# A change to a kernel

A Trainium2 kernel in Tile. Each change is traced through the code before it is run; then its result is given, and at the end why.

## The inputs

From the reference program:

~~~python
D_MODEL = 1024
BATCH = 1
SEQ = 1024
DEPTH = 2
EPS = 1e-6
ROPE_THETA = 10000.0
MASK_VALUE = -1e30
DN_HEADS = 4
DN_DK = 128
DN_DV = 128
DN_CONV = 4
DN_CHUNK = 64
SC_CHANNELS = 512
SC_CONV = 3
HG_HEADS = 4
HG_DK = 128
HG_DV = 128
HG_CHUNK = 64
SWA_PATTERNS = ((128, 1), (512, 4), (2048, 16))
SWA_HEADS = 4
SWA_DH = 128
FFN_HIDDEN = -(-8 * D_MODEL // (3 * 256)) * 256
DN_W = DN_HEADS * DN_DK
DN_VW = DN_HEADS * DN_DV
AB_SPLITS = (2 * DN_W + DN_VW, DN_VW, DN_HEADS, DN_HEADS, SC_CHANNELS, SC_CHANNELS, SC_CHANNELS)
AB_IN = sum(AB_SPLITS)
AB_OUT = DN_VW + SC_CHANNELS
HG_W = HG_HEADS * HG_DK
HG_VW = HG_HEADS * HG_DV
SWA_W = len(SWA_PATTERNS) * SWA_HEADS * SWA_DH
CD_SPLITS = (HG_W, HG_W, HG_VW, HG_VW, SWA_W, SWA_W, SWA_W)
CD_IN = sum(CD_SPLITS)
CD_OUT = HG_VW + SWA_HEADS * SWA_DH
N_EVEN = (DEPTH + 1) // 2
N_ODD = DEPTH // 2
kernel_name = 'hybrid_deltanet_shortconv_hgrn2_dilated_swa'
_drawn_inputs = setup_inputs
def setup_inputs(seed: int = 0) -> dict:
    key = jax.random.key(seed)
    keys = iter(jax.random.split(key, 24))
    f32 = jnp.float32
    def dense(shape, fan_in):
        return jax.random.normal(next(keys), shape, f32) * (fan_in ** -0.5)
    def gain(shape):
        return 1.0 + 0.02 * jax.random.normal(next(keys), shape, f32)
    x = jax.random.normal(next(keys), (BATCH, SEQ, D_MODEL), f32)
    norm_mix_g = gain((DEPTH, D_MODEL))
    norm_ffn_g = gain((DEPTH, D_MODEL))
    norm_final_g = gain((D_MODEL,))
    ab_w_in = dense((N_EVEN, D_MODEL, AB_IN), D_MODEL)
    dn_conv_w = dense((N_EVEN, DN_CONV, 2 * DN_W + DN_VW), DN_CONV)
    dn_a_log = jnp.log(jax.random.uniform(next(keys), (N_EVEN, DN_HEADS), f32, 1.0, 16.0))
    dt = jnp.exp(jax.random.uniform(next(keys), (N_EVEN, DN_HEADS), f32, math.log(1e-3), math.log(1e-1)))
    dn_dt_bias = dt + jnp.log(-jnp.expm1(-dt))
    dn_norm_g = gain((N_EVEN, DN_DV))
    sc_conv_w = dense((N_EVEN, SC_CONV, SC_CHANNELS), SC_CONV)
    ab_w_out = dense((N_EVEN, AB_OUT, D_MODEL), AB_OUT)
    cd_w_in = dense((N_ODD, D_MODEL, CD_IN), D_MODEL)
    hg_lower_bounds = 0.1 * jax.random.normal(next(keys), (N_ODD, HG_W), f32)
    hg_norm_g = gain((N_ODD, HG_DV))
    cd_w_out = dense((N_ODD, CD_OUT, D_MODEL), CD_OUT)
    ffn_w_gate = dense((DEPTH, D_MODEL, FFN_HIDDEN), D_MODEL)
    ffn_w_up = dense((DEPTH, D_MODEL, FFN_HIDDEN), D_MODEL)
    ffn_w_down = dense((DEPTH, FFN_HIDDEN, D_MODEL), FFN_HIDDEN)
    return {'x': x, 'norm_mix_g': norm_mix_g, 'norm_ffn_g': norm_ffn_g, 'norm_final_g': norm_final_g,
            'ab_w_in': ab_w_in, 'dn_conv_w': dn_conv_w, 'dn_a_log': dn_a_log, 'dn_dt_bias': dn_dt_bias,
            'dn_norm_g': dn_norm_g, 'sc_conv_w': sc_conv_w, 'ab_w_out': ab_w_out,
            'cd_w_in': cd_w_in, 'hg_lower_bounds': hg_lower_bounds, 'hg_norm_g': hg_norm_g,
            'cd_w_out': cd_w_out, 'ffn_w_gate': ffn_w_gate, 'ffn_w_up': ffn_w_up, 'ffn_w_down': ffn_w_down}
def setup_inputs(seed=0):
    import zlib
    import numpy as np
    out = dict(_drawn_inputs(seed))
    spreads = {}
    factors = {'norm_ffn_g': 3.262, 'norm_final_g': 2.998, 'dn_norm_g': 7.178, 'hg_norm_g': 8.0}
    for name, (base, spread) in spreads.items():
        noise = np.random.default_rng([zlib.crc32(name.encode()), seed]).standard_normal(out[name].shape)
        drawn = base * np.exp(spread * noise) if base else spread * noise
        out[name] = jnp.asarray(drawn.astype(out[name].dtype))
    for name, factor in factors.items():
        out[name] = (out[name] * factor).astype(out[name].dtype)
    return out
~~~

## The kernel

This version passes the check below. Parts that the changes do not touch are left out, as marked.

~~~python
from contextlib import ExitStack
import numpy as np
import concourse.bass as bass
import concourse.tile as tile
from concourse import mybir
from concourse._compat import with_exitstack
F32 = mybir.dt.float32
F32R = mybir.dt.float32r
I32 = mybir.dt.int32
AF = mybir.ActivationFunctionType
ALU = mybir.AluOpType
PSUM = bass.MemoryType.PSUM
DRAM = bass.MemoryType.DRAM
MULT, ADD, SUB, MAX, MIN = ALU.mult, ALU.add, ALU.subtract, ALU.max, ALU.min
P = 128
T_LEN = 1024
DM = 1024
KT = DM // P
NH = 2
HT = 512
ALL = slice(0, HT)
EPS = 1e-6
NEG = -1e30
NF = 22
# ... lines 25 to 31 stand in the diff
CX = 3 * P + P + 96
def weight_chunks():
    n = [("ab", j) for j in range(16)] + [("abg", j) for j in range(12)] + [("abo", j) for j in range(8)]
    n += [("cd", j) for j in range(52)] + [("cdo", j) for j in range(8)]
    for layer in range(2):
        n += [("g", layer, f) for f in range(NF)] + [("u", layer, f) for f in range(NF)]
    return {k: i for i, k in enumerate(n)}
W_AT = weight_chunks()
@with_exitstack
def hybrid_trunk_kernel(ctx: ExitStack, tc: tile.TileContext, x_t, w_all, w_down, w_ba, vecs, c_f, c_i, c_rope, out):
    nc = tc.nc
    V, S, G, T = nc.vector, nc.scalar, nc.gpsimd, nc.tensor
    dma = nc.sync.dma_start
# ... lines 45 to 55 left out
    dr = ctx.enter_context(pool("dr", space=DRAM))
# ... lines 57 to 69 left out
    def psg():
        return ps.tile([P, HT], F32, tag="g", name="psg", bufs=2)
    def psu():
        return ps.tile([P, HT], F32, tag="u", name="psu", bufs=3)
    def psm():
        return ps.tile([P, HT], F32, tag="m", name="psm", bufs=3)
    def split(hi, lo, src, eng=V):
        S.copy(hi, src)
# ... lines 78 to 80 left out
    def wload(*names):
        us = []
        for n in names:
            us.append(unit())
            raw = ring.tile([P, DM], F32, tag="raw", name="raw", bufs=2)
            dma(raw, w_all[W_AT[n]])
            split(us[-1][:, 0, :], us[-1][:, 1, :], raw)
        return us
    def wk(w, i):
        return tuple(w[i][:, z, :].rearrange("p (k c) -> p k c", k=KT) for z in range(2))
    def mm3(o, terms, first=True, last=True, **kw):
        n = len(terms)
        for i, (lh, ll, rh, rl) in enumerate(terms):
            T.matmul(o, lh, rh, start=first and i == 0, stop=False, **kw)
            T.matmul(o, lh, rl, start=False, stop=False, **kw)
            T.matmul(o, ll, rh, start=False, stop=last and i == n - 1, **kw)
    def hk(hn, z, k):
        return hn[k // KH][z][:, k % KH, :]
    def proj(w, hn, order=range(KT), o=None, first=True, last=True):
        o = psu() if o is None else o
        mm3(o, [(w[0][:, k, :], w[1][:, k, :], hk(hn, 0, k), hk(hn, 1, k)) for k in order], first, last)
        return o
    def quarter(pool_=None, name="hn"):
        p, n = (hnp, 8) if pool_ is None else (pool_, 6)
        return tuple(p.tile([P, KH, HT], F32R, tag="hn", name=name + "hl"[z], bufs=n) for z in range(2))
    hd = [[dr.tile([P, KT, HT], F32, name=f"hd{j}{i}") for i in range(NH)] for j in range(3)]
    cat = [[dr.tile([KT, P, HT], F32, name=f"cat{i}{j}") for j in range(NH)] for i in range(2)]
    class Trunk:
# ... lines 109 to 116 left out
        def begin(self, half, src, ds=range(KT)):
            self.h[half] = [self.hp.tile([P, KH, HT], F32, tag=f"h{half}{i}", name=f"h{half}{i}", bufs=1)
# ... lines 119 to 123 left out
        def at(self, half, d):
            return self.h[half][d // KH][:, d % KH, :]
        def piece(self, half, d, eng=None, cols=ALL, n=None, alone=True):
# ... lines 127 to 136 left out
            if n == KT - 1 and alone:
# ... lines 138 to 140 left out
        def rms(self, half, cols=ALL, between=lambda: None):
# ... lines 142 to 147 left out
            for i, x in enumerate(parts):
                for j in range(n):
                    T.matmul(st[:, j:j + 1], x[:, j * P:(j + 1) * P], onesn, start=i + j == 0,
# ... lines 151 to 157 left out
        def spread(self, r):
            n = r.shape[1]
            pb = psm()[:, 0:n * P]
            for j in range(n):
                T.transpose(pb[:, j * P:(j + 1) * P], r[:, j:j + 1].to_broadcast([P, P]), ident)
            return pb
        def save(self, half, d, dst):
            dma(dst[:, d, :], self.at(half, d))
        def scale(self, half, row, pb, ks=range(KT)):
# ... lines 167 to 169 left out
        def norm(self, half, row, dg=None):
            pb = self.spread(self.rms(half) if dg is None else dg)
            hn = [quarter(), quarter()]
            for k in range(KT):
                self.scale(half, row, pb, (k,))
                split(hk(hn, 0, k), hk(hn, 1, k), self.at(half, k))
            return hn
# ... lines 177 to 179 left out
    def norm_first(tr, row, dg):
        pb = tr.spread(dg)
        b11, b21 = quarter(), quarter()
        for i, q in enumerate((b11, b21)):
            for k in (0, 2):
                tr.scale(0, row, pb, range(i * KH + k, i * KH + k + 2))
                splits(q, tr.h[0][i], ((k, k + 2),))
        return b11, b21
    class Up:
        def __init__(self, layer, left):
            self.layer, self.left, self.n = layer, left, 0
            self.hid = dr.tile([NH, NF, P, HT], F32, name=f"hid{layer}")
            self.ts = dr.tile([4, NF // 2, P, HT], F32, name=f"ts{layer}")
            self.sums_d = dr.tile([4, P, ND], F32, name=f"sd{layer}")
            self.tiles, self.mid, self.blocks, self.block = {}, {}, 0, None
# ... lines 195 to 203 left out
        def take(self):
            self.n += 1
            i = self.n - 9
            return self.right.tile([P, 2, DM], F32R, tag=f"w{i % 6}", name="w", bufs=1) if i >= 0 and i % 6 < 2 else unit()
        def part(self, f, src, left, right, later=None, u=None):
            u = u or self.take()
            c = slice(0 if left else HT, DM)
            if later:
                S.copy(u[:, 0, c], src[:, c])
# ... lines 213 to 216 left out
        def named(self, f, u, left, right):
            v = u.rearrange("p z (k c) -> p z k c", k=KT)
            for i, n in enumerate((left, right)):
                if n:
                    self.units[f][n] = tuple(v[:, z, i * KH:(i + 1) * KH] for z in range(2))
# ... lines 222 to 237 left out
        def prod(self, o, f, name, b, first=True, last=True):
            w = self.units[f][name]
            mm3(o, [(w[0][:, k, :], w[1][:, k, :], b[0][:, k, :], b[1][:, k, :]) for k in range(KH)], first, last,
                skip_group_check=True)
        def p1(self, f, b):
            self.x[f] = psu()
# ... lines 244 to 247 left out
        def snap(self, f):
            g = self.g1[f] = self.gate()
            S.copy(g, self.x[f])
# ... lines 251 to 266 left out
        def p6(self, f, t2):
            self.prod(self.x[f], f, "s2", t2, first=False)
            s = self.u2[f] = self.kept(f < 3, "u2")
            S.copy(s, self.x[f])
        def p7(self, f, t3):
            self.prod(self.x[f], f, "s3", t3, first=False)
        def add22(self, f):
            c = self.c22[f] = self.kept(f >= 3, "c22")
            S.copy(c, self.x[f])
# ... lines 276 to 305 left out
        def combine(self, f):
# ... lines 307 to 316 left out
            for i, x in enumerate((t2, t3, h0)):
                dma(self.ts[i + 1, g], x)
        def block_load(self):
            if self.blocks < ND // SB:
                c = slice(self.blocks * SB, (self.blocks + 1) * SB)
# ... lines 322 to 324 left out
                self.blocks += 1
# ... lines 326 to 338 left out
        def run(self, tr, row, b11, b21, hx, close, left, right):
# ... lines 340 to 343 left out
            with tc.manual_schedule(engines={E.PE, E.DVE, E.Activation, E.Pool, E.SP}):
                self.p7(2, t3)
                for f in range(3, NF - 1):
                    self.pair(f, b11, b21, b22, t1, t2, t3, t4)
                self.last_pair(b11, b21, b22, t1, t2, t3, t4, hx)
            self.combine(NF - 1)
        def pair(self, f, b11, b21, b22, t1, t2, t3, t4):
# ... lines 351 to 389 left out
            self.p5(f, t1, psg())
# ... lines 391 to 394 left out
        def last_pair(self, b11, b21, b22, t1, t2, t3, t4, hx):
            f = NF - 1
            raws = []
# ... lines 398 to 403 left out
            def ask(i, raw):
                n = min(2, NF // 2 - 2 * i)
                raws.append((raw.rearrange("p (f t) -> p f t", f=2)[:, 0:n], n))
                dma(raws[-1][0], self.hid[0, 2 * i:2 * i + n].rearrange("f p t -> p f t"))
            def operand(p=None):
                raw, n = raws.pop(0)
                q = (p or hnp).tile([P, KH, HT], F32R, tag="hn", name="hidq", bufs=6 if p else 8)
# ... lines 411 to 448 left out
            self.p5(f, t1, psg())
# ... lines 450 to 457 left out
            x = self.bank = psu()
            for k in range(NF // 2):
                w, b = self.lead_w[k // 8], self.lead[k // 2]
                c = slice(k % 8 * P, k % 8 * P + P)
                mm3(x, [(w[:, 0, c], w[:, 1, c], b[:, k % 2, :], b[:, 2 + k % 2, :])], k == 0, k == NF // 2 - 1,
                    skip_group_check=True)
            self.end(f, t4, b22)
        def turn(self, tr, row, b11, b21, hx, close, left, right):
            def sub(eng, dst, x, y):
                eng.tensor_tensor(dst, x, y, op=SUB)
            xa = hx.tile([P, 2, DM], F32, tag="hn", name="xa", bufs=6)
            xu = hx.tile([P, 2, DM], F32R, tag="hn", name="xu", bufs=6)
            for i, kind in enumerate("gu"):
# ... lines 471 to 489 left out
            self.p2(0, b21, psg())
            pb = tr.spread(dg)
            self.p1(1, b11)
            self.p2(1, b21, psg())
# ... lines 494 to 498 left out
            lo, hi = slice(0, 2), slice(2, 4)
# ... lines 500 to 502 left out
            def comb(t, dst, x, y, between=lambda: None):
                for c in (lo, hi):
                    sub(V, dst[:, c, :], x[:, c, :], y[:, c, :])
# ... lines 506 to 595 left out
            q = p.tile([P, KH, HT], F32R, tag="hn", name="hidq", bufs=b)
# ... lines 597 to 600 left out
        def add(half, d, o, cols=ALL, done=True):
# ... lines 602 to 684 left out
    def mixer_ab(hn, rb, hp, tr, first, second, close, wba):
# ... lines 686 to 700 left out
        def lead(o, half, carry=None):
# ... lines 702 to 720 left out
        def ba_rows(half, bat):
            for tt in range(4):
                c = half * 32 + tt * 8
                T.matmul(sums[:, c:c + 8], bat[:, tt * P:(tt + 1) * P], sel, start=True, stop=True)
        early = {}
        os3 = [proj(wk(wqk, 0), hn[0]), proj(wk(wqk, 1), hn[0])]
        ob = ba_sum(0)
        r = tr.rms(0)
        os3.append(proj(wk(wvz, 0), hn[0], range(KH), last=False))
        pb = tr.spread(r)
        proj(wk(wvz, 0), hn[0], range(KH, KT), os3[2], first=False)
        second(0)
        S.copy(rb[0], pb)
        for which, o in enumerate(os3):
            early[0, which] = lead(o, 0)
        bat = ba_take(0, ob)
        early[0, 3] = proj(wk(wvz, 1), hn[0])
        ba_rows(0, bat)
        second(1)
        early[1, 0] = proj(wk(wqk, 0), hn[1])
        ob = ba_sum(1)
        second(2)
        early[1, 1] = proj(wk(wqk, 1), hn[1])
# ... lines 744 to 746 left out
        with ExitStack() as es:
# ... lines 748 to 755 left out
            def scalars():
                with ExitStack() as e2:
# ... lines 758 to 781 left out
                    yield
                    o = psm()
                    g2 = sca["g"].rearrange("p c h -> p (c h)")
                    T.matmul(o[:, 0:32], tri, g2, start=True, stop=True)
                    T.matmul(o[:, 32:64], ones, g2, start=True, stop=True)
# ... lines 787 to 789 left out
                    yield
                    o = psm()
                    T.transpose(o[:32, 0:P], sca["gc"].rearrange("p c h -> p (c h)"), ident)
# ... lines 793 to 802 left out
            def z_gate(h, half, w, o=None):
                o = o or proj(w, hn[half])
# ... lines 805 to 811 left out
            def short_conv(tick):
                def ticked(w, half):
                    o = psu()
                    for k in range(KT):
                        proj(w, hn[half], (k,), o, first=k == 0, last=k == KT - 1)
                        if k < KT - 1:
                            tick()
                    return o
                for hh in range(2):
                    wb = wload(("abg", 2 * hh), ("abg", 2 * hh + 1))
                    for i in range(2):
                        h = 2 * hh + i
                        w = wload(("abg", 4 + h), ("abg", 8 + h))
                        cs = fil.tile([P, 2 + T_LEN], F32, tag="cs", name="cs", bufs=1)
                        G.memset(cs[:, 0:2], 0.0)
                        for half in range(NH):
# ... lines 828 to 831 left out
                            tick()
# ... lines 833 to 842 left out
                            tick()
# ... lines 844 to 848 left out
                            tick()
            ea = es.enter_context(ExitStack())
            if True:
# ... lines 852 to 854 left out
                def conv_silu(h, which, w, half, carry, d):
                    xp = early.pop((h * 2 + half, which), None) or proj(w, hn[half])
# ... lines 857 to 872 left out
                def chunk_mats(h, half, kk, v):
# ... lines 874 to 878 left out
                    for i, (src, at0) in enumerate(((kk[:, 0, :], 0), (v, P), (kk[:, 1, :], None))):
                        o = psm()
                        for c in range(4):
                            T.transpose(o[:, c * P:(c + 1) * P], src[:, c * P:(c + 1) * P], ident)
                        if at0 is not None:
                            S.copy(cx[:, :, at0:at0 + P], o.rearrange("p (c d) -> p c d", c=4))
# ... lines 885 to 908 left out
                    for c2 in range(2):
                        o = psg()
                        for i in range(2):
                            c = c2 * 2 + i
                            T.matmul(o[:, i * 256:(i + 1) * 256].rearrange("p (a t) -> p a t", a=2),
# ... lines 914 to 922 left out
                    yield
                    o = psm()
                    for c in range(4):
                        T.transpose(o[:, c * P:(c + 1) * P], nn[:, c, :], ident)
# ... lines 927 to 941 left out
                for u in range(8):
                    h, half = divmod(u, 2)
                    if half == 0:
                        wqk, wvz = first if h == 0 else (wload(("ab", h), ("ab", 4 + h)),
                                                         wload(("ab", 8 + h), ("ab", 12 + h)))
# ... lines 947 to 958 left out
            def inverses():
# ... lines 960 to 974 left out
                with ExitStack() as e2:
# ... lines 976 to 982 left out
                    T.transpose(o[:32, 0:P], sca["bk"].rearrange("p c h -> p (c h)"), ident)
# ... lines 984 to 1013 left out
            def delta(yd, xd, load_al, load_cx):
# ... lines 1015 to 1028 left out
                def level1(c, lv):
                    yt, x64, e0 = yts[c % 2], x64s[c % 2], c * 4
                    for h in range(4):
                        for r in (0, 64):
                            T.matmul(lv[r:r + 32, h * 32:(h + 1) * 32], als[c][r + 32:r + 64, h, r:r + 32],
                                     yd[r + 32:r + 64, e0 + h, :], start=True, stop=True)
                    yield
# ... lines 1036 to 1044 left out
                def level2(c, lv):
                    yt, x64, z1 = yts[c % 2], x64s[c % 2], z1s.pop(c)
                    for h in range(4):
                        for r in (0, 64):
                            T.matmul(lv[r:r + 32, 256 + h * 32:256 + (h + 1) * 32], xd[r:r + 32, c * 4 + h, :],
                                     z1[r:r + 32, h, :], start=True, stop=True)
                    yield
# ... lines 1052 to 1057 left out
                def level3(c, lv):
                    al, yt = als.pop(c), yts[c % 2]
                    for h in range(4):
                        T.matmul(lv[0:64, 256 + h * 64:256 + (h + 1) * 64], al[64:128, h, 0:64],
                                 yt[64:128, h, 64:128], start=True, stop=True)
                    yield
                    z2 = z2s[c] = bp.tile([64, 4, 64], F32, tag="z2", name="z2", bufs=1)
                    S.copy(z2, lv[0:64, 256:512].rearrange("p (h t) -> p h t", h=4))
                    load_al(c + 3)
                def level4(c, lv):
                    yt, x64, z2 = yts[c % 2], x64s[c % 2], z2s.pop(c)
                    for h in range(4):
                        T.matmul(lv[0:64, h * 64:(h + 1) * 64], x64[:, h, :], z2[:, h, :], start=True, stop=True)
                    yield
# ... lines 1072 to 1075 left out
                def given(c):
                    kc, sp_ = kcs.pop(c), sts[c]
                    pk = psm()
                    for h in range(4):
                        T.matmul(pk[:, h * P:(h + 1) * P], kc[:, h, :], sp_[:, h, :], start=True, stop=True)
# ... lines 1081 to 1085 left out
                def values(c):
                    r = rhs.pop(c) if c else cxs[c][:, :, P:2 * P]
                    pu = psm()
                    for h in range(4):
                        T.matmul(pu[:, h * P:(h + 1) * P], ys[c][:, h, :], r[:, h, :], start=True, stop=True)
# ... lines 1091 to 1095 left out
                    S.copy(u, v4(pu))
                    uu[c] = u, u2
                def state(c):
                    cx, sp_, u2 = cxs[c], sts[c], uu[c][1]
                    p2 = psm()
                    for h in range(4):
                        T.matmul(p2[:, h * P:(h + 1) * P], cx[:, h, 0:P], u2[:, h, :], start=True, stop=True)
# ... lines 1103 to 1109 left out
                def outputs(c):
                    cx, sp_, u = cxs[c], sts[c], uu.pop(c)[0]
                    po = psm()
                    for h in range(4):
                        if c:
                            T.matmul(po[:, h * P:(h + 1) * P], cx[:, h, 3 * P:4 * P], sp_[:, h, :],
                                     start=True, stop=False)
                        T.matmul(po[:, h * P:(h + 1) * P], cx[:, h, 2 * P:3 * P], u[:, h, :], start=c == 0, stop=True)
                    load_cx(c + 3)
                    os_ = os_all[c] = bt("os")
                    V.tensor_copy(os_, v4(po))
                    oq = bt("oq", bufs=1)
                    S.activation(oq, v4(po), AF.Square)
                    ss = us[c] = bt("ss", [4])
                    V.tensor_reduce(ss, oq, axis=mybir.AxisListType.X, op=ADD)
                def gated(c):
                    half, cc = divmod(c, 4)
# ... lines 1127 to 1137 left out
                    for h in range(4):
                        T.transpose(o[:, h * P:(h + 1) * P], on[:, h, :], ident)
# ... lines 1140 to 1144 left out
                def levels(*fs):
                    fs = [(f, c) for f, c in fs if 0 <= c < 8]
                    if fs:
                        o = psg()
# ... lines 1149 to 1152 left out
                for c in range(-3, 8):
                    if c >= 1:
# ... lines 1155 to 1157 left out
                        yield 3
                    if c > -3:
# ... lines 1160 to 1162 left out
                        yield 3
# ... lines 1164 to 1168 left out
                    yield 3
                gated(6)
                yield 3
                yield 4
                gated(7)
            def small():
                yield 4
                step(8, 0)
                yield 12
                parts = inverses()
                yield 84
                yield from delta(*parts)
            work, left = small(), [0]
            def tick():
                left[0] -= 1
                if left[0] < 1:
                    left[0] = next(work, 1000)
            with tc.manual_schedule(engines={mybir.EngineType.PE}):
                left[0] = next(work)
                short_conv(tick)
                for _ in work:
# ... lines 1190 to 1196 stand in the diff
        with ExitStack() as es:
            def tl(tag, shape=(HT,), bufs=1):
                return wp.tile([P] + list(shape), F32, tag=tag, name=tag, bufs=bufs)
            def hl(tag, shape=(HT,), bufs=1):
# ... lines 1201 to 1216 stand in the diff
            raw = vec[:, R_LB:R_LB + 4]
            V.tensor_tensor(e, raw, raw, op=SUB)
            S.activation(e, e, AF.Exp)
            V.reciprocal(s2, e)
            V.tensor_tensor(e, e, s2, op=MULT)
            V.tensor_tensor(lb, e, e, op=SUB)
            V.tensor_scalar(omlb, lb, -1.0, 1.0, op0=MULT, op1=ADD)
            rmask = hl("rmask")
            dma(rmask, c_f[:, C_RM:C_END])
# ... lines 1226 to 1246 stand in the diff
                    tick(1)
                    o = proj(wk(w, 1), hn[half])
                    S.activation(q, o, AF.Tanh, scale=0.5)
                    with tc.high_priority(offset=200):
                        V.scalar_tensor_tensor(q, q, 1.0, o, op0=ADD, op1=MULT)
                    tick(1)
            def hgrn(h, half, states):
                b, q = raws[h, half]
                kk = hl("kk", bufs=2)
                t = hl("t", bufs=1)
                S.activation(t, b, AF.Exp, scale=-1.0)
                V.tensor_scalar(b, t, 1.0, None, op0=ADD)
                V.reciprocal(b, b)
                V.scalar_tensor_tensor(kk, t, omlb[:, h:h + 1], b, op0=MULT, op1=MULT)
                S.activation(t, b, AF.Ln, scale=omlb[:, h:h + 1], bias=lb[:, h:h + 1])
                V.tensor_tensor_scan(b, rmask, t, 0.0, op0=MULT, op1=ADD)
                def decayed(bs):
                    n = HT // (2 * bs)
# ... lines 1265 to 1271 stand in the diff
                    if bs > 1:
                        V.tensor_tensor(mb[:, :, 0, :], ref, bb[:, :, 0, :], op=SUB)
                        S.activation(m, m, AF.Exp)
                        V.tensor_tensor(mb[:, :, 0, :], mb[:, :, 0, :], kb[:, :, 0, :], op=MULT)
                    else:
                        S.activation(mb[:, :, 1, :], mb[:, :, 1, :], AF.Exp)
                        G.tensor_copy(mb[:, :, 0, :], kb[:, :, 0, :])
                    V.tensor_tensor(mb[:, :, 1, :], mb[:, :, 1, :], qb[:, :, 1, :], op=MULT)
                    return m
                def blocks(od, a, x):
                    for c in range(4):
                        for r in range(4):
                            z = slice(c * P + r * 32, c * P + (r + 1) * 32)
                            T.matmul(od[r * 32:(r + 1) * 32, c * 32:(c + 1) * 32], a[:, z], x[:, z],
# ... lines 1286 to 1325 stand in the diff
                V.tensor_tensor(q, q, t, op=MULT)
                ebl = hl("ebl", (4,), 2)
                V.tensor_copy(ebl, c4(t)[:, :, P - 1])
# ... lines 1329 to 1354 stand in the diff
                    if c < 3:
                        d = st[:, c, :]
                    else:
                        d = states[h] = carry
                    if before[c] is None:
                        V.tensor_copy(d, oc)
                    else:
                        V.scalar_tensor_tensor(d, before[c], ebl[:, c:c + 1], oc, op0=MULT, op1=ADD)
# ... lines 1363 to 1369 stand in the diff
                                 start=False, stop=True)
                os_ = hl("e4", (4, P), 3)
                V.tensor_copy(os_, c4(po))
                oq = hl("e4", (4, P), 3)
                S.activation(oq, c4(po), AF.Square)
                ss = hl("ss", (4,), 2)
                V.tensor_reduce(ss, oq, axis=mybir.AxisListType.X, op=ADD)
                V.tensor_scalar(ss, ss, 1.0 / P, 4 * EPS, op0=MULT, op1=ADD)
                rr = hl("rr", (4,), 2)
                G.tensor_tensor(rr, ss, mhalf[:, 0:4], op=ALU.pow)
                V.tensor_tensor(os_, os_, rr[:, :, None].to_broadcast([P, 4, P]), op=MULT)
                yield
                yield
                o = psg()
                for c in range(4):
                    T.transpose(o[:, c * P:(c + 1) * P], os_[:, c, :], ident)
                go = hl("e4", (4, P), 3)
                V.tensor_scalar(go, c4(o), vec[:, R_HGG:R_HGG + 1], 0.5, op0=MULT, op1=MULT)
                dma(scr_g[half, h].rearrange("p (c t) -> p c t", c=4), go)
                yield
            def hgrn_gates():
                ws = [wload(("cd", 12 + 2 * i), ("cd", 13 + 2 * i)) for i in range(2)]
                for half in range(NH):
                    for h in range(4):
                        oc = hl("e4", bufs=3)
                        dma(oc, scr_g[half, h])
                        xg = hl("e4", bufs=3)
                        S.activation(xg, proj(wk(ws[h // 2], h % 2), hn[half]), AF.Tanh, scale=0.5)
                        V.scalar_tensor_tensor(xg, xg, 1.0, oc, op0=ADD, op1=MULT)
                        dma(catd[half][h], xg)
                        yield
            def in_order(p, half, ap):
                if p == 0:
                    return ap[:, half * HT:(half + 1) * HT]
# ... lines 1404 to 1411 stand in the diff
                    mm3(o, [(hk(hn[tt // 4], 0, k)[:, t], hk(hn[tt // 4], 1, k)[:, t], v[k // 2][:, 0, k % 2],
                             v[k // 2][:, 1, k % 2]) for k in ks], ks[0] == 0, ks[-1] == KT - 1)
                def put(tt, o):
                    vs = tl("sw", bufs=2)
                    S.copy(vs, o)
                    dma(scr_v[p, tt * P:(tt + 1) * P, :], vs)
                for tts in ((0, 1, 2), (3,), (4,), (5, 6, 7)):
                    os_ = [psu() for _ in tts]
                    for ks in ((range(0, 2), range(2, 4), range(4, 6), range(6, 8)) if len(tts) > 1 else (range(KT),)):
                        for tt, o in zip(tts, os_):
                            part(o, tt, ks)
                        tick(0.75 if len(tts) > 1 else 1)
                    for tt, o in zip(tts, os_):
                        put(tt, o)
            def swa_qk(h, p, tick):
                w = wload(("cd", 16 + p * 4 + h), ("cd", 28 + p * 4 + h))
                r = (None, 4, 16)[p]
                qk = [tl("q", (T_LEN,), 2), tl("k", (T_LEN,), 2)]
                for half in range(NH):
                    s = slice(half * HT, (half + 1) * HT)
                    for i, z in enumerate(qk):
                        o = proj(wk(w, i), hn[half])
                        sw = tl("sw", bufs=2)
                        S.copy(sw[0:64], o[64:128])
                        S.copy(sw[64:128], o[0:64])
# ... lines 1437 to 1442 left out
                        tick(1)
                return qk
            def values(h, p):
                vp = tl("vp", (8, P), 2)
                sv = scr_v[p][:, h * P:(h + 1) * P]
# ... lines 1448 to 1461 left out
            class Attend:
                def __init__(self, h, p, q, k, vp):
                    self.h, self.p, self.q, self.k, self.vp = h, p, q, k, vp
                    self.tiles = [1 + ((p == 0 and j > 0) or (p == 1 and j % 2 == 1)) for j in range(8)]
                    self.sc, self.pt, self.po = {}, {}, None
                    self.st = tl("stat", (8, 2), 3)
                def blocks(self, n):
                    a = 0
                    for j in (2 * n, 2 * n + 1):
                        m = self.tiles[j]
                        yield j, j % 4, m, slice(a, a + m * P)
                        a += m * P
                def scores(self, n):
# ... lines 1475 to 1477 left out
                    for j, jj, m, z in self.blocks(n):
                        T.matmul(o[:, z], self.q[:, j * P:(j + 1) * P], self.k[:, (j - m + 1) * P:(j + 1) * P],
                                 start=True, stop=True)
                    s = self.sc[n] = tl("sc", bufs=2)
                    for j, jj, m, z in self.blocks(n):
# ... lines 1483 to 1486 left out
                def short_scores(self):
                    o = psm()
                    for j in range(8):
                        for e in range(2):
                            t = slice(j * P + e * 64, j * P + e * 64 + 64)
                            c = (j ^ e) * 64
                            T.matmul(o[e * 64:(e + 1) * 64, c:c + 64], self.q[:, t], self.k[:, t],
                                     start=True, stop=True, tile_position=(0, e * 64))
                    s = self.sc = tl("sc", bufs=2)
                    for j in range(8):
                        z = slice(j * 64, (j + 1) * 64)
# ... lines 1498 to 1500 left out
                def short_flip(self, n):
                    o = psm()
                    for i in range(2):
                        T.transpose(o[:, i * P:(i + 1) * P], self.sc[:, (n + i) * P:(n + i + 1) * P], ident)
                    for i in range(2):
                        pt = self.pt[n + i] = diag[i]
                        copy, z = (V.tensor_copy if i else S.copy), o[:, i * P:(i + 1) * P]
                        copy(pt[0:64, 0:256].rearrange("p (a t) -> p a t", t=64)[:, 0::3],
                             z[0:64].rearrange("p (a t) -> p a t", t=64))
                        copy(pt[64:128, 128:192], z[64:128, 0:64])
                        copy(pt[64:128, 64:128], z[64:128, 64:128])
                def flip(self, n):
# ... lines 1513 to 1516 left out
                    for j, jj, m, z in self.blocks(n):
                        for i in range(z.start, z.stop, P):
                            T.transpose(o[:, i:i + P], s[:, i:i + P], ident)
                    pt = self.pt[n] = tl("pt", bufs=2)
                    (V.tensor_copy if n % 2 else S.copy)(pt[:, 0:z.stop], o[:, 0:z.stop])
# ... lines 1522 to 1528 left out
                def output(self, n):
                    pt = self.pt.pop(n)
                    if n % 2 == 0:
                        self.po = psm()
                    po = self.po
                    for j, jj, m, z in self.blocks(n):
                        for i in range(m):
                            T.matmul(po[:, jj * P:(jj + 1) * P], pt[:, z.start + i * P:z.start + (i + 1) * P],
# ... lines 1537 to 1541 left out
                    S.copy(ol[:, :, 0:P], po.rearrange("p (j d) -> p j d", j=4))
# ... lines 1543 to 1561 left out
            def combine(h, g, ol, sums):
# ... lines 1563 to 1569 left out
                yield
# ... lines 1571 to 1588 left out
                yield
                yield
                o = psu()
                for j in range(4):
                    T.transpose(o[:, j * P:(j + 1) * P], t[0][:, j, 0:P], ident)
                go = tl("sw", bufs=2)
                S.copy(go, o)
                dma(catd[g][4 + h], go)
            done_c, have_c, have_v = [0], [0], [0]
            def chain():
# ... lines 1599 to 1605 stand in the diff
            ready, late, diag = [], [], []
            def local():
                line = [None, None]
                while True:
                    nxt = None
                    if ready:
# ... lines 1612 to 1625 left out
                    yield
# ... lines 1627 to 1629 left out
            def tick(cost):
                acc[0] += cost
                if acc[0] >= 1:
                    acc[0] -= 1
                    next(loc)
                    next(hg_chain, None)
            def feed_hgrn():
# ... lines 1637 to 1648 stand in the diff
                    wp = es.enter_context(pool("swa", side="right"))
                    rope = tl("rope", (2, T_LEN))
                    dma(rope, c_rope)
# ... lines 1652 to 1661 stand in the diff
                    ready.append([Attend(h, p, q, k, values(h, p)), 0])
                    feed_hgrn()
            gates = hgrn_gates()
            while done_c[0] < 8:
                next(hg_chain, None)
            for _ in gates:
                tick(1)
            while ready or busy[0]:
# ... lines 1670 to 1676 left out
    hn = [[quarter(), quarter()] for _ in range(NH)]
    rb = [hp.tile([P, HT], F32, name=f"rb{half}") for half in range(NH)]
    def scaled_in(half, d):
        x, g = tr.at(half, d), vec[:, R_MIX + d:R_MIX + d + 1]
        hi, lo = hk(hn[half], 0, d), hk(hn[half], 1, d)
        S.activation(hi, x, AF.Copy, scale=g)
        V.scalar_tensor_tensor(lo, x, g, hi.bitcast(F32), op0=MULT, op1=SUB)
    def second(step, r=[]):
        if step < 2:
            for d in range(KH * step, KH * step + KH):
                scaled_in(1, d)
            if step:
                squares(1, range(KT))
        elif step == 2:
            r.append(tr.rms(1))
        else:
            S.copy(rb[1], tr.spread(r.pop()))
# ... lines 1694 to 1709 left out
    tr.load(0, x_t[0], range(4, KT))
    dma(cf[:, 0:P], c_f[:, 0:P])
    wraw, wba = hp.tile([P, KT, 8], F32, name="wba_raw"), hp.tile([P, KT, 32], F32, name="wba")
# ... lines 1713 to 1724 left out
    for d in range(4, KT):
# ... lines 1726 to 1730 left out
    V.tensor_tensor(wba[:, :, 0:8], wraw, vec[:, R_MIX:R_MIX + KT, None].to_broadcast([P, KT, 8]), op=MULT)
    squares(0, range(5, KT))
    residual = x_t
    def finish(half, dg):
        pb = tr.spread(dg)
        for k in range(KT):
            tr.scale(half, R_FIN, pb, (k,))
            if k % 2:
                dma(out[half, k - 1:k + 1].rearrange("k p t -> p k t"), tr.h[half][k // KH][:, k % KH - 1:k % KH + 1, :])
    def gain(half, d, cols=ALL):
        h = tr.at(half, d)[:, cols]
        S.activation(h, h, AF.Copy, scale=vec[:, R_FIN + d:R_FIN + d + 1])
    def scaled(half, cols, pb):
        for a, b in ((0, 4), (4, 6), (6, 8)):
            h = tr.h[half][a // KH][:, a % KH:a % KH + b - a, cols]
            V.tensor_tensor(h, h, pb[:, None, :].to_broadcast([P, b - a, pb.shape[1]]), op=MULT)
            dma(out[half, a:b, :, cols].rearrange("k p t -> p k t"), h)
    for layer in range(2):
        if layer == 0:
            mixer_ab(hn, rb, hp, tr, first, second, es.close, wba)
        else:
# ... lines 1752 to 1754 left out
            mixer_cd(hn, hp, lambda: hn.append(tr.norm(1, R_MIX + KT, dg1)), es.close)
        es = ExitStack()
        tr = Trunk(es)
        row = R_FFN + layer * KT
        for half in range(NH):
            steps = out_proj(("abo", "cdo")[layer], cat[layer][half], tr, residual[half],
                             (4, 5, 6, 7, 0, 1, 2, 3), half, hp)
            for d, _ in enumerate(steps):
# ... lines 1763 to 1775 left out
        with ExitStack() as fes:
# ... lines 1777 to 1780 left out
            def after(half, d, cols):
                with tc.high_priority(offset=100):
                    tr.piece(half, d, cols=cols, n=(d + half * KH) % KT, alone=half == 1)
# ... lines 1784 to 1787 left out
            def step(q):
                if q == 0:
                    nxt.append(tr.rms(0))
                if q == 1:
                    if layer == 0:
                        nxt.append(tr.norm(0, R_MIX + KT, nxt.pop()))
# ... lines 1794 to 1797 left out
        hn, residual = nxt, hd[1]
    es.close()
def shape_constants():
# ... lines 1801 to 1813 left out
    for n, b in enumerate(LV_SMALL):
        ci[:, n, :] = (s // (2 * b) == t // (2 * b)) & (s % (2 * b) < b) & (t % (2 * b) >= b)
    inv = (10000.0 ** (-np.arange(64) * 2.0 / P)).astype(np.float32)
    ang = np.arange(T_LEN, dtype=np.float32)[None, :] * inv[:, None]
    c, sn = np.cos(ang.astype(np.float64)), np.sin(ang.astype(np.float64))
    rope = np.zeros((P, 2, T_LEN), np.float32)
# ... lines 1820 to 1822 left out
def laid_out(i):
    def cols(w, n):
        return w.reshape(KT, P, n, P).transpose(2, 1, 0, 3).reshape(n, P, DM)
    ab, cd = i["ab_w_in"][0], i["cd_w_in"][0]
    cd = cols(cd, 52)
    for n, m in VGROUPS:
        cd[n:n + m] = cd[n:n + m].reshape(m, P, m, KT // m, P).transpose(2, 1, 3, 0, 4).reshape(m, P, DM)
    blocks = [cols(ab[:, :2048], 16), cols(ab[:, 2056:], 12), cols(i["ab_w_out"][0], 8),
              cd, cols(i["cd_w_out"][0], 8)]
    for layer in range(2):
        blocks += [cols(i["ffn_w_gate"][layer], NF), cols(i["ffn_w_up"][layer], NF)]
    w_all = np.concatenate(blocks, axis=0)
# ... lines 1835 to 1837 left out
    x_t = np.ascontiguousarray(i["x"][0].reshape(NH, HT, KT, P).transpose(0, 3, 2, 1))
    w_ba = np.ascontiguousarray(ab[:, 2048:2056].reshape(KT, P, 8).transpose(1, 0, 2))
# ... lines 1840 to 1843 left out
    vecs = np.concatenate([rows.T, np.broadcast_to(adt, (P, 8))], axis=1)
    return [x_t, w_all, w_down, w_ba, np.ascontiguousarray(vecs)] + shape_constants()
def kernel(**inputs):
# ... lines 1847 to 1851 left out
    for i, a in enumerate(laid_out({k: np.asarray(v) for k, v in inputs.items()})):
        arrays[f"in_{i}_dram"] = a
        args.append(nc.dram_tensor(f"in_{i}_dram", a.shape, mybir.dt.from_np(a.dtype), kind="ExternalInput").ap())
    args.append(nc.dram_tensor("out_0_dram", (NH, KT, P, HT), F32, kind="ExternalOutput").ap())
# ... lines 1856 to 1859 left out
    return np.ascontiguousarray(o.transpose(0, 3, 1, 2)).reshape(1, T_LEN, DM)
~~~

## The check

Each version is built for the chip and then run in the instruction-level simulator with its race detector on. The run must end, and the outputs must be finite and agree with the reference within bounds. A version can fail by a data race, a semaphore race, a deadlock, NaN or inf, wrong values, a read of memory that it has not written, or a refusal by the build. The simulator fills memory that was never written with NaN and refuses most reads of bytes that still belong to an earlier tile. Tile gives a tile its slot at its first write; tiles of one tag take their slots in the order in which the code first writes them, while other ready work may be reordered; a deadlock over slots is found when the kernel is built.

## Change 1, to the kernel above

~~~diff
--- before.py
+++ after.py
@@ -25,7 +25,7 @@
 KH = KT // 2
 ND = 4 * (NF // 2) * P
 SB = 256
-VGROUPS = ((8, 2), (10, 2), (40, 4), (44, 4), (48, 4))
+VGROUPS = ((8, 4), (40, 4), (44, 4), (48, 4))
 R_MIX, R_FFN, R_FIN, R_CONV, R_SC, R_DNG, R_HGG, R_LB, R_ADT, R_END = 0, 16, 32, 40, 88, 100, 101, 102, 106, 114
 C_ID, C_DIA, C_SEL, C_SWA, C_SW2, C_TRI, C_DM, C_RM, C_END = 0, 128, 160, 168, 424, 552, 680, 808, 1320
 LV_SMALL = (1, 2, 4, 8, 16)
@@ -1190,7 +1190,7 @@
                     pass
     def mixer_cd(hn, hp, second, close):
         catd = cat[1]
-        scr_v = dr.tile([3, T_LEN, HT], F32, name="scr_v")
+        scr_v = dr.tile([4, T_LEN, HT], F32, name="scr_v")
         scr_o = dr.tile([4, 2, T_LEN, 132], F32, name="scr_o")
         scr_g = dr.tile([NH, 4, P, HT], F32, name="scr_g")
         SCALE = P ** -0.5
@@ -1201,16 +1201,6 @@
                 return hp.tile([P] + list(shape), F32, tag=tag, name=tag, bufs=bufs)
             def c4(ap):
                 return ap.rearrange("p (c t) -> p c t", c=4)
-            def v_rows(w, tick, dst, tts=range(8)):
-                v = [u.rearrange("p z (k e) -> p z k e", k=KH) for u in w]
-                for tt in tts:
-                    half, j = divmod(tt, 4)
-                    o = psu()
-                    t = slice(j * P, (j + 1) * P)
-                    mm3(o[:, 0:256], [(hk(hn[half], 0, k)[:, t], hk(hn[half], 1, k)[:, t], v[k // KH][:, 0, k % KH],
-                                       v[k // KH][:, 1, k % KH]) for k in range(KT)])
-                    dst(tt, o[:, 0:256])
-                    tick(0.5)
             lb, omlb = hl("lb", (4,)), hl("omlb", (4,))
             es2 = hl("lbe", (8,))
             e, s2 = es2[:, 0:4], es2[:, 4:8]
@@ -1226,21 +1216,12 @@
             attn = hl("attn", (4, P))
             G.memset(attn, 0.0)
             st, carry = hl("st", (3, P)), hl("carry", (P,))
-            vts, raws = {}, {}
-            def hgrn_v(pair, w, tick, tts=range(8)):
-                def put(tt, o):
-                    half, j = divmod(tt, 4)
-                    if j == 0:
-                        vts[pair, half] = hl(f"vt{half}", (4, 256))
-                    S.copy(vts[pair, half][:, j, :], o)
-                v_rows(w, tick, put, tts)
+            raws = {}
             def hgrn_w(h):
                 return wload(("cd", 4 + h), ("cd", h))
-            def hgrn_vw(pair):
-                return wload(("cd", 8 + pair * 2), ("cd", 9 + pair * 2))
             def hgrn_fq(h, w, tick, halves=range(NH)):
                 for half in halves:
-                    b, q = raws[h, half] = hl("b", bufs=3), hl("q", bufs=3)
+                    b, q = raws[h, half] = hl("b", bufs=4), hl("q", bufs=4)
                     o = proj(wk(w, 0), hn[half])
                     with tc.high_priority(offset=200):
                         V.tensor_scalar(b, o, -44.0, None, op0=MAX)
@@ -1265,7 +1246,7 @@
                     def v4(ap):
                         return ap.rearrange("p (n a j) -> p n a j", a=2, j=bs)
                     bb, kb, qb = v4(b), v4(kk), v4(q)
-                    m = hl("m", bufs=3)
+                    m = hl("m", bufs=3) if bs < 64 else hl("e4", (4, P), 3).rearrange("p c t -> p (c t)")
                     mb = v4(m)
                     ref = bb[:, :, 0, bs - 1:bs].to_broadcast([P, n, bs])
                     V.tensor_tensor(mb[:, :, 1, :], bb[:, :, 1, :], ref, op=SUB)
@@ -1286,40 +1267,43 @@
                                      start=True, stop=True, tile_position=(0, r * 32))
                 def take(lev, od):
                     V.copy_predicated(ac, ci[:, lev, None, :].to_broadcast([P, 4, 32]), c4(od))
-                ms = [decayed(1), decayed(2)]
+                ms = [decayed(1), decayed(2), decayed(4)]
                 yield
                 yield
                 ac = hl("ac", (4, 32))
                 od = psg()
                 blocks(od[:, 0:P], kk, q)
-                for i in range(2):
-                    blocks(od[:, (i + 1) * P:(i + 2) * P], ms[i], ms[i])
+                for i, m in enumerate(ms):
+                    blocks(od[:, (i + 1) * P:(i + 2) * P], m, m)
                 V.tensor_tensor(ac, c4(od[:, 0:P]), dia32[:, None, :].to_broadcast([P, 4, 32]), op=MULT)
-                for i in range(2):
+                for i in range(3):
                     take(i, od[:, (i + 1) * P:(i + 2) * P])
-                ms = [decayed(4), decayed(8)]
+                ms = [decayed(8), decayed(16), decayed(32), decayed(64)]
+                yield
                 yield
                 od = psg()
                 for i in range(2):
                     blocks(od[:, i * P:(i + 1) * P], ms[i], ms[i])
-                for i in range(2):
-                    take(i + 2, od[:, i * P:(i + 1) * P])
-                ms = [decayed(16), decayed(32)]
-                yield
-                od = psg()
-                blocks(od[:, 0:P], ms[0], ms[0])
-                m = ms[1]
+                m = ms[2]
                 for c in range(4):
                     for r in (0, 64):
-                        T.matmul(od[r:r + 32, P + c * 32:P + (c + 1) * 32], m[:, c * P + r:c * P + r + 32],
+                        T.matmul(od[r:r + 32, 2 * P + c * 32:2 * P + (c + 1) * 32], m[:, c * P + r:c * P + r + 32],
                                  m[:, c * P + r + 32:c * P + r + 64], start=True, stop=True, tile_position=(0, r))
-                take(4, od[:, 0:P])
+                m = ms[3]
+                for c in range(4):
+                    r, z = c % 2 * 64, 3 * P + c // 2 * 64
+                    T.matmul(od[r:r + 64, z:z + 64], m[:, c * P:c * P + 64], m[:, c * P + 64:(c + 1) * P],
+                             start=True, stop=True, tile_position=(0, r))
+                for i in range(2):
+                    take(i + 3, od[:, i * P:(i + 1) * P])
                 for r in (0, 64):
-                    S.copy(attn[r:r + 32, :, r + 32:r + 64], c4(od[r:r + 32, P:2 * P]))
+                    S.copy(attn[r:r + 32, :, r + 32:r + 64], c4(od[r:r + 32, 2 * P:3 * P]))
+                for r in range(2):
+                    S.copy(attn[0:64, r::2, 64:128],
+                           od[r * 64:(r + 1) * 64, 3 * P:4 * P].rearrange("p (c t) -> p c t", c=2))
                 for r in range(4):
                     z = slice(r * 32, (r + 1) * 32)
                     G.tensor_copy(attn[z, :, z], ac[z])
-                m = decayed(64)
                 b3 = c4(b)
                 t = hl("t", bufs=1)
                 S.activation(t, b, AF.Exp)
@@ -1329,26 +1313,21 @@
                 V.tensor_tensor(b3, b3[:, :, P - 1:P].to_broadcast([P, 4, P]), b3, op=SUB)
                 S.activation(b, b, AF.Exp)
                 V.tensor_tensor(kk, kk, b, op=MULT)
+                while not have_v[0]:
+                    yield
+                vt = hl("vt", (4, P), 2)
+                dma(vt, scr_v[3, half * HT:(half + 1) * HT, h * P:(h + 1) * P].rearrange("(c i) d -> i c d", i=P))
                 yield
-                od = psg()
-                for c in range(4):
-                    r, z = c % 2 * 64, c // 2 * 64
-                    T.matmul(od[r:r + 64, z:z + 64], m[:, c * P:c * P + 64], m[:, c * P + 64:(c + 1) * P],
-                             start=True, stop=True, tile_position=(0, r))
-                for r in range(2):
-                    S.copy(attn[0:64, r::2, 64:128], od[r * 64:(r + 1) * 64, 0:P].rearrange("p (c t) -> p c t", c=2))
                 kt = hl("e4", (4, P), 3)
                 o = psg()
                 for c in range(4):
                     T.transpose(o[:, c * P:(c + 1) * P], kk[:, c * P:(c + 1) * P], ident)
                 S.copy(kt, c4(o))
                 yield
-                vt = vts[h // 2, half]
-                hv = slice(h % 2 * P, h % 2 * P + P)
                 last = half == NH - 1
                 o = psg()
                 for c in range(4 - last):
-                    T.matmul(o[:, c * P:(c + 1) * P], kt[:, c, :], vt[:, c, hv], start=True, stop=True)
+                    T.matmul(o[:, c * P:(c + 1) * P], kt[:, c, :], vt[:, c, :], start=True, stop=True)
                 before = [states.get(h)] + [st[:, c, :] for c in range(3)]
                 for c in range(4 - last):
                     oc = o[:, c * P:(c + 1) * P]
@@ -1363,7 +1342,7 @@
                 yield
                 po = psg()
                 for c in range(4):
-                    T.matmul(po[:, c * P:(c + 1) * P], attn[:, c, :], vt[:, c, hv],
+                    T.matmul(po[:, c * P:(c + 1) * P], attn[:, c, :], vt[:, c, :],
                              start=True, stop=before[c] is None)
                     if before[c] is not None:
                         T.matmul(po[:, c * P:(c + 1) * P], q[:, c * P:(c + 1) * P], before[c],
@@ -1404,8 +1383,8 @@
                 if p == 1:
                     return ap.rearrange("p (r i) -> p i r", r=4)[:, half * P:(half + 1) * P, :]
                 return ap.rearrange("p (r i) -> p i r", r=16)[:, half * 32:(half + 1) * 32, :]
-            def swa_v(p, tick):
-                w = wload(*(("cd", 40 + p * 4 + i) for i in range(4)))
+            def v_rows(p, tick):
+                w = wload(*(("cd", (8 if p == 3 else 40 + p * 4) + i) for i in range(4)))
                 v = [u.rearrange("p z (k e) -> p z k e", k=2) for u in w]
                 def part(o, tt, ks):
                     t = slice(tt % 4 * P, tt % 4 * P + P)
@@ -1599,7 +1578,7 @@
                 states = {}
                 for u in range(8):
                     h, half = divmod(u, 2)
-                    while have_c[0] <= h or have_v[0] <= h // 2:
+                    while (h, half) not in raws:
                         yield
                     yield from hgrn(h, half, states)
                     done_c[0] = u + 1
@@ -1637,12 +1616,10 @@
                 if have_c[0] < 4 and done_c[0] >= 2 * have_c[0] - 1:
                     hgrn_fq(have_c[0], hgrn_w(have_c[0]), tick)
                     have_c[0] += 1
-                if have_v[0] < 2 and done_c[0] >= 4 * have_v[0]:
-                    hgrn_v(have_v[0], hgrn_vw(have_v[0]), tick)
-                    have_v[0] += 1
-            wf, wv = hgrn_w(0), hgrn_vw(0)
+            wf = [hgrn_w(h) for h in range(2)]
             for half in range(NH):
-                hgrn_fq(0, wf, tick, (half,))
+                for h in range(2):
+                    hgrn_fq(h, wf[h], tick, (half,))
                 if half == 0:
                     second()
                     close()
@@ -1652,10 +1629,11 @@
                     for i in range(2):
                         diag.append(tl(f"dp{i}", (256,)))
                         G.memset(diag[i], 0.0)
-                hgrn_v(0, wv, tick, range(half * 4, half * 4 + 4))
-            have_c[0] = have_v[0] = 1
+            have_c[0] = 2
+            v_rows(3, tick)
+            have_v[0] = 1
             for p in (1, 2, 0):
-                swa_v(p, tick)
+                v_rows(p, tick)
                 feed_hgrn()
                 for h in range(4):
                     q, k = swa_qk(h, p, tick)
~~~

### Trace

1. Hunks in order.
 - VGROUPS: `(8, 2), (10, 2)` become `(8, 4)`, so host layout of cd chunks 8 to 11.
 - `scr_v`: DRAM, first dimension 3 becomes 4.
 - Old `v_rows` (HGRN values by pairs) removed.
 - `vts`, `hgrn_v`, `hgrn_vw` removed; tags `b` and `q` go from 3 to 4 bufs.
 - `decayed`: for `bs` 64 the tile `m` moves from tag `m` to tag `e4`.
 - `hgrn` regrouped: levels 1, 2, 4 together, then 8, 16, 32, 64 in one PSUM tile; `attn` copies move up.
 - `vt` is now a tile loaded by DMA from `scr_v[3]`, after a spin on `have_v[0]`.
 - State and output matmuls use `vt[:, c, :]`.
 - `swa_v` renamed `v_rows`, with chunk base 8 for `p == 3`.
 - `chain`: the wait changes from `have_c[0] <= h or have_v[0] <= h // 2` to `(h, half) not in raws`.
 - `feed_hgrn` loses its value branch. The prologue runs heads 0 and 1 per half, sets `have_c[0] = 2`, runs `v_rows(3, tick)`, sets `have_v[0] = 1`.

2. VGROUPS and `v_rows(3)`. Does the layout match the reader? For `(8, 4)` the host reshapes with `KT // m` = 2 k-blocks of width 4·P = 512 per chunk. The reader uses `rearrange("p z (k e) -> p z k e", k=2)` and `v[k // 2][:, 0, k % 2]`: four chunks of two k-blocks, 512 columns. They agree. For `p == 3` chunks 8..11 are named; otherwise 40, 44, 48 as before.

3. `scr_v[3]`. `put` writes `scr_v[p, tt * P:(tt + 1) * P, :]`, rows in token order, since `t = slice(tt % 4 * P, ...)` is taken from `hn[tt // 4]`. The reader takes rows `half * HT` to `(half + 1) * HT`, columns `h * P`, as `(c i) d -> i c d`: 128 by 4 by 128, the shape of `vt`. `have_v[0] = 1` follows the whole `v_rows(3, tick)`, so the load is traced after all eight stores. The `while not have_v[0]: yield` closes this read.

4. Intra-chunk levels. The first PSUM tile has the diagonal at 0:128 and levels 0, 1, 2 at 128 to 512: one full 2 KiB bank. The second holds level 8 at 0, level 16 at 128, level 32 at 256 and level 64 at 384: for `c` = 0..3, `r` is 0, 64, 0, 64 and `z` is 384, 384, 448, 448, ending at 512. `take(i + 3, ...)` uses predicate indices 3 and 4, which `LV_SMALL` assigns to block sizes 8 and 16. The copy `attn[0:64, r::2, 64:128]` reads chunks r and r+2, matching `c // 2`. Values agree with the old placement.

5. Slots. Tag `m` needs three tiles for levels 1, 2, 4, then three for 8, 16, 32; the first three are last read by matmuls traced before the next requests. Level 64 takes one `e4` slot, last read in the second `od`; `kt` comes afterwards. No cycle shows there.

6. Slots of `b` and `q`. The prologue creates (0,0), (1,0), (0,1), (1,1): four. `feed_hgrn` asks for head 2 when `done_c[0] >= 3`, so (0,0), (0,1), (1,0) are finished and two slots are free. Head 3 asks at 5, when (1,1) and (2,0) are finished as well. Enough.

7. The changed wait in `chain`. Who sets the flag, and is it set after the data? The assignment is `b, q = raws[h, half] = hl("b", bufs=4), hl("q", bufs=4)`, at the top of the loop body, before any write. Then come `proj(wk(w, 0), ...)`, `V.tensor_scalar(b, o, -44.0, None, op0=MAX)`, and `tick(1)`. Only after that tick follow `S.activation(q, o, AF.Tanh, scale=0.5)` and the `V.scalar_tensor_tensor(q, ...)`. So at the first tick `raws` has the key, `b` is written, `q` is not.

8. First trip by hand. `hgrn_fq(0, wf[0], tick, (0,))`: `raws[0, 0]` is set, `b` is written, `tick(1)`. In `tick`, `acc[0] += cost`, then `if acc[0] >= 1` runs `next(loc)` and `next(hg_chain, None)`. The initial `acc` is in a left-out part; any start from 0 makes this tick fire. `chain` starts with `u = 0`, `h, half = 0, 0`; the `while (h, half) not in raws` is false at once, and `hgrn(0, 0, states)` is entered.

9. What `hgrn` does before its first yield. It takes `b, q = raws[h, half]`, writes `kk`, `t` and `b`, and evaluates `ms = [decayed(1), decayed(2), decayed(4)]`. `decayed` is a plain function. It forms `qb = v4(q)` and issues `V.tensor_tensor(mb[:, :, 1, :], mb[:, :, 1, :], qb[:, :, 1, :], op=MULT)`. That read of `q` is traced before either write of `q`. The first `yield` comes only after all three calls.

10. Does another line hold it back? In the old version `have_c[0]` stayed 0 until both halves of head 0 were complete, so ticks inside `hgrn_fq` only spun. The new flag has no such property. `have_c` is no longer tested by `chain`, and `have_v` is tested much later, after the decays. Dependencies follow traced order, so the later Tanh write of `q` can only be ordered behind the read, not ahead of it. Nothing earlier ever wrote this `q` tile, and its slot is given at its first write, which has not happened.

11. Could the tick miss? If the hidden start of `acc` delayed it, the next tick comes at the end of the same `hgrn_fq` pass, after `q` is written. An ordinary start at 0 fires the first one. Were (0,0) spared, a waiting chain could meet the same gap on a later key, since each key is published before its `q`.

12. Weighing. Layout, DRAM order, PSUM columns and slots hold up. The early publication of `raws` makes three `decayed` multiplies read an unwritten `q` on the very first tick, by trace order and so on every schedule. The forecast is a refused read of memory never written. A build stop over the slotless tile, or NaN appearing on the way, is a less likely name for the same fault.

Verdict before the run: it reads memory that it has not written, or goes out of bounds (chance of passing: 4 in 100).

### Result

The version read memory that it had not written, or went out of bounds.

~~~text
RuntimeError: Attempt to read data for sbuf tensor q_9337 (id: 1089) accessed memory that's potentially conflicting with
  - hidq_8714 (line 596, id: 1004)
  - hidq_8751 (line 596, id: 1009)
~~~

## Trying a fix

Steps 7 to 9 found this fault. The unwritten tile is q_9337 (id 1089); hidq_8714 (id 1004) and hidq_8751 (id 1009), both from line 596, are earlier tiles on those bytes. The key in `raws` must appear only after both writes of `q`.

~~~diff
--- before.py
+++ after.py
@@ -1222,5 +1222,5 @@
             def hgrn_fq(h, w, tick, halves=range(NH)):
                 for half in halves:
-                    b, q = raws[h, half] = hl("b", bufs=4), hl("q", bufs=4)
+                    b, q = hl("b", bufs=4), hl("q", bufs=4)
                     o = proj(wk(w, 0), hn[half])
                     with tc.high_priority(offset=200):
@@ -1231,4 +1231,5 @@
                     with tc.high_priority(offset=200):
                         V.scalar_tensor_tensor(q, q, 1.0, o, op0=ADD, op1=MULT)
+                    raws[h, half] = b, q
                     tick(1)
             def hgrn(h, half, states):
~~~

The key now follows the write of `b` and both writes of `q`, so no tick can enter `hgrn` sooner, for any head or half. The tick after it may still start the chain before the other head's projections. Four slots of `b` and `q` cover that, and heads 2 and 3 wait on `done_c`. What remains is a fault hidden behind the early stop; a pass is likely. Chance of passing: 86 in 100.

The patched version passed the check.

The pass confirms that publishing the key after `q` is written removes the refused read. The order is a cure; it gives up only a start on a pass's own key at that pass's first `tick(1)`, which is the faulty start. The cause's "must appear only after both writes" is too strict: the key could also stand straight after that tick, since no tick comes between that place and `q`'s writes, or `chain` could test another flag. The patched version was not run on a chip.

## Why change 1 failed

A key that lets a generator start may appear only where no tick can resume the generator as far as a read of a tile under that key before the code has traced that tile's writes. Tile orders a read after a write that the code traces first, and a write traced later cannot protect it. The passing kernel was protected by the old test `have_c[0] <= h`.

A chip would be harmed: by the code's order the multiplies take stale bytes as `q`, giving wrong attention terms (not run).

The trace in hindsight. Steps 7 to 10 decided it. Step 8 rests on the left-out start of `acc`; the result agrees with a tick that fires in the gap, though the message does not say for which head and half. Step 10's "its slot is given at its first write, which has not happened" is true of the code order; the message shows that the read was still tried at an address, so step 12's alternative of a build stop is settled against. Recounted: four `b` and four `q` tiles in the prologue, 512 columns in each of the two `od` tiles, two k-blocks per value chunk; all hold. The patched version's pass supports steps 2 to 6 on layout and slots in the simulator. One count in step 6 is off: when head 2 asks, three of the four pairs are finished, so three slots are free, not "two slots are free"; its conclusion that the slots suffice holds.

To carry over. When a change lets a generator start on an earlier signal, such as a key's presence in a dictionary instead of a counter raised afterwards, check that, at each tick that can resume the generator, every tile that it reads before its next yield is already written in the code's order.
